# A change to a kernel

A Trainium2 kernel in raw Bass. Each change is traced through the code before it is run; then its result is given, and at the end why.

## The inputs

From the reference program:

~~~python
D_MODEL = 1024
BATCH = 1
SEQ = 1024
DEPTH = 1
D_FF = 2816
POOL_WIDTH = D_MODEL // 2
POOL_WINDOWS = (2, 4, 8, 16)
N_POOL_GROUPS = len(POOL_WINDOWS)
POOL_GROUP = POOL_WIDTH // N_POOL_GROUPS
N_SB_HEADS = 8
SB_HEAD_DIM = 64
SB_WIDTH = N_SB_HEADS * SB_HEAD_DIM
Q_BLOCK = 128
IN_WIDTH = POOL_WIDTH + 3 * SB_WIDTH + 2 * D_MODEL
RMS_EPS = 1e-6
kernel_name = "macaron_pool_stickbreaking_gated_hybrid"
_drawn_inputs = setup_inputs
def setup_inputs(seed: int = 0) -> dict:
    key = jax.random.key(seed)
    ks = jax.random.split(key, 20)
    f32 = jnp.float32
    def w(k, shape, fan_in):
        return jax.random.normal(k, shape, f32) * (fan_in ** -0.5)
    def gain(k, shape):
        return 1.0 + 0.05 * jax.random.normal(k, shape, f32)
    L = DEPTH
    return {
        "x": jax.random.normal(ks[0], (BATCH, SEQ, D_MODEL), f32),
        "ffn1_norm": gain(ks[1], (L, D_MODEL)),
        "ffn1_w_gate_up": w(ks[2], (L, D_MODEL, 2 * D_FF), D_MODEL),
        "ffn1_w_down": w(ks[3], (L, D_FF, D_MODEL), D_FF),
        "mix_norm": gain(ks[4], (L, D_MODEL)),
        "w_in": w(ks[5], (L, D_MODEL, IN_WIDTH), D_MODEL),
        "pool_w_group": w(ks[6], (L, N_POOL_GROUPS, POOL_GROUP, POOL_GROUP), POOL_GROUP),
        "pool_scale": gain(ks[7], (L, POOL_WIDTH)),
        "w_branch_pool": w(ks[8], (L, POOL_WIDTH, D_MODEL), POOL_WIDTH),
        "w_branch_attn": w(ks[9], (L, SB_WIDTH, D_MODEL), SB_WIDTH),
        "w_out": w(ks[10], (L, D_MODEL, D_MODEL), D_MODEL),
        "ffn2_norm": gain(ks[11], (L, D_MODEL)),
        "ffn2_w_gate_up": w(ks[12], (L, D_MODEL, 2 * D_FF), D_MODEL),
        "ffn2_w_down": w(ks[13], (L, D_FF, D_MODEL), D_FF),
        "final_norm": gain(ks[14], (D_MODEL,)),
    }
def setup_inputs(seed=0):
    import zlib
    import numpy as np
    out = dict(_drawn_inputs(seed))
    spreads = {}
    factors = {'pool_scale': 2.817, 'ffn2_norm': 3.247}
    for name, (base, spread) in spreads.items():
        noise = np.random.default_rng([zlib.crc32(name.encode()), seed]).standard_normal(out[name].shape)
        drawn = base * np.exp(spread * noise) if base else spread * noise
        out[name] = __import__('jax').numpy.asarray(drawn.astype(out[name].dtype))
    for name, factor in factors.items():
        out[name] = (out[name] * factor).astype(out[name].dtype)
    return out
~~~

## The kernel

This version passes the check below. Parts that the changes do not touch are left out, as marked.

~~~python
from contextlib import ExitStack
import concourse.bass as bass
from concourse import mybir
P = 128
SEQ, DM, DFF = 1024, 1024, 2816
PW, SBW, HD = 512, 512, 64
WINDOWS = (2, 4, 8, 16)
EPS = 1e-6
KT = DM // P
NT = SEQ // P
HALF = SEQ // 2
FT = DFF // P
PAIRS = FT // 2
BR = PW // P
QSCALE = float(HD) ** -0.5
PAD = max(WINDOWS)
TA = NT // 2
# ... lines 18 to 24 left out
Q_GATE = Q_QK + 4
Q_C = Q_GATE + KT
Q_N3 = Q_C + KT // 2
# ... lines 28 to 33 left out
U_C = U_GATE + KT
# ... lines 35 to 37 left out
D_C = D_F1 + PAIRS
D_F2 = D_C + KT // 2
A_F1, A_C, A_F2 = 2 * D_F1, 2 * D_C, 2 * D_F2
def quad_of(g):
# ... lines 42 to 51 left out
    if g < U_F2:
        return Q_C + (g - U_C) // 2
# ... lines 54 to 66 left out
STEPS = attention_steps()
NS = len(STEPS)
def carry_ops(x):
    return 0 if x["last"] else (1 if x["first"] or not x["diag"] else 2)
CARRIES = [sum(carry_ops(x) for x in STEPS[:s]) for s in range(NS + 1)]
GROUPS = [sum(x["last"] for x in STEPS[:s]) for s in range(NS + 1)]
# ... lines 73 to 79 left out
def macaron_layer(nc, x, ffn1_norm, ffn1_w_gate_up, ffn1_w_down, mix_norm, w_in, pool_w_group, pool_scale,
# ... lines 81 to 86 left out
    with ctx:
# ... lines 88 to 98 left out
        def o_part(u, pair, th, rows=slice(0, P)):
# ... lines 100 to 102 left out
        w_raw = at("w_raw", [P, 2, 2, KT, P], f32, R0)
# ... lines 104 to 112 left out
        mean_sq = at("mean_sq", [P, 4, NT], f32, o + 192)
        rstd = at("rstd", [P, 4, NT], f32, o + 320)
        pscale = at("pscale", [P, len(WINDOWS)], f32, o + 448)
        mean_eps = at("mean_eps", [P, 4, NT], f32, o + 480)
# ... lines 117 to 120 left out
        h = at("h", [P, NT, DM], f32, X0)
        o = X0 + NT * DM * FB
# ... lines 123 to 127 left out
        prod = at("prod", [P, SEQ], f32, o + 40960)
# ... lines 129 to 132 left out
        sg = at("sg", [P, 2, HALF], f32, o + 45056)
        xn = at("xn", [P, 2, DM], f32, o + 49152)
        sg2 = at("sg2", [P, 2, HALF], f32, o + 49152)
# ... lines 136 to 139 left out
        yp_hi = at("yp_hi", [P, BR, SEQ], f32r, X0 + 16384)
        yp_lo = at("yp_lo", [P, BR, SEQ], f32r, X0 + 32768)
# ... lines 142 to 150 left out
        a_lo = at("a_lo", [P, 2, HALF], f32r, o + 28672)
        ost_hi = at("ost_hi", [P, HALF], f32r, o + 32768)
        ost_lo = at("ost_lo", [P, HALF], f32r, o + 34816)
        gst = at("gst", [P, 2, HALF], f32, o + 36864)
        XP = PAD + SEQ
        xpad = at("xpad", [P, 2, XP], f32, o)
        s_a = at("s_a", [P, XP], f32, o + 2 * XP * FB)
        s_b = at("s_b", [P, XP], f32, o + 3 * XP * FB)
        o += 4 * XP * FB
        y_hi = at("y_hi", [P, 2, SEQ], f32r, o)
        y_lo = at("y_lo", [P, 2, SEQ], f32r, o + 8192)
        wg_raw = at("wg_raw", [P, 4, P], f32, o + 16384)
        pst = at("pst", [P, 4, HALF], f32, o)
        assert o + 18432 <= nc.sbuf_usable_end and X0 + 32768 + 57344 <= nc.sbuf_usable_end
        bank = ctx.enter_context(nc.psum_tensor("bank", [P, 8, HALF], f32))
        h_dram = nc.dram_tensor("h_dram", (NT, P, DM), f32, kind="Internal").ap()
        kv_dram = nc.dram_tensor("kv_dram", (2, 2, P, 3 * SEQ), f32, kind="Internal").ap()
        o_dram = nc.dram_tensor("o_dram", (2, BR, P, SEQ), f32, kind="Internal").ap()
        g_dram = nc.dram_tensor("g_dram", (KT, 2, P, 3, HALF), f32, kind="Internal").ap()
        def sem(name):
            return ctx.enter_context(nc.semaphore(name))
        x_in = [sem(f"x_in{t}") for t in range(NT)]
        gain_in = sem("gain_in")
        raw_in = [sem(f"raw_in{i}") for i in range(2)]
        wd_in = sem("wd_in")
        pool_in = sem("pool_in")
        pair_in = [sem(f"pair_in{i}") for i in range(2)]
        branch_in = sem("branch_in")
        h_in = sem("h_in")
        gt_in = [sem(f"gt_in{i}") for i in range(2)]
        h_sp = sem("h_sp")
        v_sp = sem("v_sp")
        qk_sp = [sem(f"qk_sp{i}") for i in range(2)]
        y_sp = [sem(f"y_sp{b}") for b in range(4)]
        o_sp = sem("o_sp")
        g_sp = [sem(f"g_sp{i}") for i in range(2)]
        out_sp = [sem(f"out_sp{i}") for i in range(2)]
        const_set = sem("const_set")
        pos_set = sem("pos_set")
        half_set = sem("half_set")
        mix_set = sem("mix_set")
        whi = sem("whi")
        wlo = sem("wlo")
        wpiece = sem("wpiece")
        wdhi = sem("wdhi")
        wdlo = sem("wdlo")
        wghi = sem("wghi")
        wglo = sem("wglo")
        acc_ready = sem("acc_ready")
        acc_free = [sem(f"acc_free{b}") for b in range(4)]
        d_ready = sem("d_ready")
        d_free = sem("d_free")
        ms_ok = sem("ms_ok")
        eps_ok = sem("eps_ok")
        rstd_ok = sem("rstd_ok")
        xn_ok = sem("xn_ok")
        uhi = sem("uhi")
        tr_ready = sem("tr_ready")
        tr_free = sem("tr_free")
        sig_ok = sem("sig_ok")
        gated = sem("gated")
        mix_ok = sem("mix_ok")
        ahi_t = sem("ahi_t")
        alo_t = sem("alo_t")
# ... lines 215 to 234 left out
        o_last = sem("o_last")
# ... lines 236 to 249 left out
        def _(sp_):
            def load_unit(g, a_src, b_src):
                dst = w_raw[:, g_slot(g)]
                if not (isinstance(g, int) and g < 2):
# ... lines 254 to 260 left out
            def unit(g, par, a_src, b_src):
                parity[0] = par
                load_unit(g, a_src, b_src)
            def load_wd(d, src):
                if not (isinstance(d, int) and d == 0):
# ... lines 266 to 268 left out
            def load_gain(k):
                if k:
                    sp_.wait_ge(xn_ok, NT * k)
                if k == 2:
                    sp_.wait_ge(acc_ready, 4 * Q_B)
                sp_.dma_start(gain[:, :], gains[k].partition_broadcast(P).rearrange("p o n -> p (o n)")).then_inc(gain_in, 16)
            def gate_up(which, g, par, t):
                unit(g, par, gu_dram[which][:, 0, :, t, :], gu_dram[which][:, 1, :, t, :])
# ... lines 277 to 281 left out
            for t in range(2, NT):
# ... lines 283 to 296 left out
            for t in range(NT):
                sp_.wait_ge(d_free, AHEAD + 16 * NORM_D[1] + 2 * t + 2)
                sp_.dma_start(h_dram[t], h[:, t, :]).then_inc(h_sp, 16)
            sp_.wait_ge(xn_ok, 2 * NT)
            sp_.wait_ge(uhi, 2 * 2 * NT)
            for b in range(4):
                sp_.wait_ge(acc_free[b], Q_N2 + NQ)
            sp_.wait_ge(tr_free, 2 * 2 * (NT - TA))
# ... lines 305 to 308 left out
            def pool_branch_unit(u):
# ... lines 310 to 312 left out
                for ab in range(2):
                    t = 4 * u + 2 * ab
                    sp_.dma_start(w_raw[:, g % 2, ab].rearrange("p (k t) f -> p k t f", t=2),
                                  bp_cols[:, :, t:t + 2, :]).then_inc(raw_in[g % 2], 16)
            def spill_v():
                for b in range(4):
                    sp_.wait_ge(acc_free[b], Q_V[0] + 1)
# ... lines 320 to 322 left out
            def spill_qk(m):
                for b in range(4):
                    sp_.wait_ge(acc_free[b], Q_QK + m + 1)
                for part, t_ in ((0, qk_hi), (1, qk_lo)):
                    sp_.dma_start(kv_dram[part, m, :, 0:2 * SEQ], t_[:, m, :].bitcast(f32)).then_inc(qk_sp[m], 16)
            def spill_pool_branch(m):
                for b in range(4):
                    sp_.wait_ge(acc_free[b], Q_B + m + 1)
# ... lines 331 to 347 left out
            def load_branch_unit(j):
# ... lines 349 to 351 left out
                for k in range(0, BR, 2):
                    sp_.dma_start(w_raw[:, g % 2, 0, k:k + 2, :], ba_cols[:, k:k + 2, j, :]).then_inc(raw_in[g % 2], 16)
            def gate_place(th):
                return w_raw[:, th].rearrange("p a k f -> p (a k f)")[:, BR * P:]
            def load_gates(j, th):
                if j:
                    sp_.wait_ge(mix_ok, 2 * (j - 1) + th + 1)
                sp_.dma_start(gate_place(th), g_dram[j, th].rearrange("p a n -> p (a n)")).then_inc(gt_in[th], 16)
            def load_outputs():
                sp_.wait_ge(acc_ready, 4 * (Q_C - 1) + 2)
                sp_.wait_ge(o_sp, AHEAD + 32 * (2 * GROUPS[NS] - 1))
                for part, u in ((0, u_hi), (1, u_lo)):
# ... lines 364 to 367 left out
                    sp_.dma_start(o_part(u, 1, 1, slice(0, P // 2)).bitcast(f32),
                                  o_dram[part, 1, 0:P // 2, HALF:]).then_inc(branch_in, 16)
            for it in range(2):
                for s in range(NS + 2):
# ... lines 372 to 377 left out
                    if s and s % FILL == 0:
                        fb = s // FILL - 1
                        j, b = 4 * it + fb // 4, fb % 4
                        sp_.wait_ge(acc_free[b], Q_GATE + j + 1)
                        sp_.dma_start(g_dram[j, b // 2, :, b % 2, :], gst[:, fb % 2, :]).then_inc(g_sp[fb % 2], 16)
                    if s >= 2 and STEPS[s - 2]["last"] and not (it == 1 and s == NS + 1):
                        x_ = STEPS[s - 2]
                        pair = 2 * (1 - it) + x_["slot"]
                        rows = slice(64 * x_["e"], 64 * x_["e"] + 64)
                        cols = slice(x_["qc"] * HALF, (x_["qc"] + 1) * HALF)
# ... lines 388 to 390 left out
                    if it == 0 and s >= 2 and (s - 1) % (NS // 2) == 0:
                        slot = (s - 1) // (NS // 2) - 1
                        if slot == 0:
                            sp_.wait_ge(v_sp, 64)
                        sp_.wait_ge(qk_sp[slot], 32)
                        sp_.wait_ge(pv_ok, (slot + 1) * NS // 2)
                        for part, qk_, v_ in ((0, qk_hi, v_hi), (1, qk_lo, v_lo)):
                            sp_.dma_start(qk_[:, slot, :].bitcast(f32),
                                          kv_dram[part, slot, :, 0:2 * SEQ]).then_inc(pair_in[slot], 16)
                            sp_.dma_start(v_[:, slot, :].bitcast(f32),
                                          kv_dram[part, slot, :, 2 * SEQ:]).then_inc(pair_in[slot], 16)
                    if it == 1 and s == 3 * GUNIT + PIECES + 3:
                        sp_.wait_ge(whi, U_C + 1)
                        sp_.wait_ge(wlo, U_C + 1)
                        for b in range(4):
                            sp_.wait_ge(y_sp[b], 16 * KT // 2)
                        for b in range(2):
                            sp_.wait_ge(g_sp[b], AHEAD + GBANKS // 2 * 16)
                        for th in range(2):
                            load_gates(0, th)
                        load_outputs()
            load_branch_unit(2)
            for b in range(2):
                sp_.wait_ge(g_sp[b], AHEAD + 2 * GBANKS // 2 * 16)
            sp_.wait_ge(pv_ok, 2 * NS)
            sp_.wait_ge(olo, AHEAD + 2 * GROUPS[NS])
            load_wd(D_C, wd_rows[1][:, 0])
            load_branch_unit(3)
# ... lines 419 to 427 stand in the diff
                if j >= 2 and j + 2 < KT:
                    load_branch_unit(j + 2)
                for th in range(2):
                    load_gates(j + 1, th)
                if j % 2:
                    load_wd(D_C + (j + 1) // 2, wd_rows[1][:, (j + 1) // 2])
            for t in range(2):
                sp_.wait_ge(mix_ok, 2 * (KT - 1) + t + 1)
                gate_up(1, U_F2 + t, t, t)
            load_wd(D_F2, wd_rows[2][:, 0])
            with sp_.Fori(0, PAIRS - 1) as i:
                gate_up(1, U_F2 + 2 * i + 2, 0, 2 * i + 2)
                gate_up(1, U_F2 + 2 * i + 3, 1, 2 * i + 3)
                load_wd(D_F2 + i + 1, wd_rows[2][:, i + 1])
            load_gain(3)
            for t in range(NT):
                sp_.wait_ge(xn_ok, 3 * NT + t + 1)
                sp_.dma_start(out_rows[t], xn[:, t % 2, :]).then_inc(out_sp[t % 2], 16)
            for i in range(2):
                sp_.wait_ge(out_sp[i], NT // 2 * 16)
        @block.tensor
        def _(pe):
            def wait_bank(b, q):
                if not (isinstance(q, int) and q == 0):
                    pe.wait_ge(acc_free[b], q)
            def transposes(k, t):
                pe.wait_ge(xn_ok, NT * k + t + 1)
                if t == TA:
                    pe.wait_ge(d_free, AHEAD + 16 * (NORM_D[k] + 1 if k else 0))
                if t >= TA + 2:
                    pe.wait_ge(tr_free, 2 * (NT - TA) * k + 2 * (t - 2 - TA) + 2)
                for j in range(2):
# ... lines 460 to 462 left out
                    for n in range(4):
                        last = nc.tensor.transpose(bank[:, b, n * P:(n + 1) * P],
                                                   xn[:, t % 2, (4 * j + n) * P:(4 * j + n + 1) * P], ident[:, :])
                    last.then_inc(acc_ready if t < TA else tr_ready, 1)
# ... lines 467 to 474 left out
            def unit_quad(g, par, q, fresh=None):
# ... lines 476 to 480 left out
                for b in range(4):
                    th, ab = b // 2, b % 2
                    wait_bank(b, q)
                    cols = slice(th * HALF, (th + 1) * HALF)
                    parts = 1
                    if fresh is not None and th == 0:
                        parts = (NT - TA) // 2
                    elif fresh is not None and ab == 0:
                        pe.wait_ge(tr_free, 2 * (NT - TA) * (fresh + 1))
                    for part in range(parts):
                        n = 3 * KT // parts
                        last = products(bank[:, b, :], par, ab, lambda kt: u_hi[:, kt, cols],
                                        lambda kt: u_lo[:, kt, cols], part=(part * n, (part + 1) * n))
                        if parts > 1:
                            if part == parts - 1:
                                last.then_inc(acc_ready, 1)
                            transposes(fresh, TA + parts * b + part)
                    if parts == 1:
                        last.then_inc(acc_ready, 1)
            def down_tile(d, o, ft):
# ... lines 501 to 503 left out
                toks, cols = slice(t * P, (t + 1) * P), slice(dh * HALF, (dh + 1) * HALF)
                for p in range(3):
                    last = nc.tensor.matmul(bank[:, 4 + o % 4, :], (act_lo if p == 1 else act_hi)[:, ft, toks],
# ... lines 507 to 510 left out
            def down(d, outputs):
                for o in outputs:
                    if o == 0:
                        pe.wait_ge(alo_t, 2 * d + 1)
# ... lines 515 to 518 left out
                        pe.wait_ge(alo_t, 2 * d + 2)
# ... lines 520 to 522 left out
            def down_then_norm(d, k):
                for t in range(NT):
# ... lines 525 to 539 left out
            def v_quad(m):
# ... lines 541 to 543 left out
                for b in range(4):
                    wait_bank(b, q)
                    for t in (2 * b, 2 * b + 1):
                        toks = slice(t * P, (t + 1) * P)
                        for n in range(3 * KT):
                            kt, p = n // 3, n % 3
                            last = nc.tensor.matmul(
                                bank[:, b, (t % 2) * 256:(t % 2) * 256 + 256], (u_lo if p == 1 else u_hi)[:, kt, toks],
                                (w_lo if p == 2 else w_hi)[:, g % 2, :, kt, :], start=n == 0, stop=n == 3 * KT - 1)
                    last.then_inc(acc_ready, 1)
            def group_quad(m):
                pe.wait_ge(ylo, 2 * m + 2)
                pe.wait_ge(wglo, 1)
                for b in range(4):
                    th, ab = b // 2, b % 2
                    wait_bank(b, Q_G[m])
                    cols = slice(th * HALF, (th + 1) * HALF)
                    nc.tensor.matmul(bank[:, b, :], wg_hi[:, 2 * m + ab, :], y_hi[:, ab, cols], start=True, stop=False)
                    nc.tensor.matmul(bank[:, b, :], wg_hi[:, 2 * m + ab, :], y_lo[:, ab, cols], start=False, stop=False)
                    nc.tensor.matmul(bank[:, b, :], wg_lo[:, 2 * m + ab, :], y_hi[:, ab, cols],
                                     start=False, stop=True).then_inc(acc_ready, 1)
            def branch_sum(b, weights, rhs_hi, rhs_lo):
                for n in range(3 * BR):
                    kt, p = n // 3, n % 3
                    last = nc.tensor.matmul(bank[:, b, :], weights(w_lo if p == 2 else w_hi, kt),
                                            (rhs_lo if p == 1 else rhs_hi)(kt), start=n == 0, stop=n == 3 * BR - 1)
                last.then_inc(acc_ready, 1)
            def pool_branch_quad(m):
# ... lines 572 to 577 left out
                for b in range(4):
                    wait_bank(b, Q_B + m)
                    cols = slice(b // 2 * HALF, (b // 2 + 1) * HALF)
# ... lines 581 to 590 left out
            def logits(s, i, x_):
# ... lines 592 to 595 left out
                rows = slice(64 * x_["e"], 64 * x_["e"] + 64)
                keys = slice(SEQ + x_["kb"] * P, SEQ + (x_["kb"] + 1) * P)
                qs = slice(x_["q0"], (x_["qc"] + 1) * HALF)
                dst = bank[:, 4 + s % 3, x_["c0"]:HALF]
# ... lines 600 to 604 left out
                if x_["diag"]:
                    last = nc.tensor.matmul(bank[:, 4 + s % 3, x_["c0"]:x_["c0"] + P], ident_r[:, :], not_before[:, :],
                                            start=False, stop=True, skip_group_check=True)
                last.then_inc(z_ok, 1)
            def subtract_sums(s, i, x_):
                pe.wait_ge(splo, NS * i + s + 1)
                b, c0 = 4 + s % 3, x_["c0"]
                nc.tensor.matmul(bank[:, b, c0:HALF], neg_tri[:, :], sp_hi[:, s % 2, c0:HALF], start=False,
                                 stop=False, skip_group_check=True)
                last = nc.tensor.matmul(bank[:, b, c0:HALF], neg_tri[:, :], sp_lo[:, s % 2, c0:HALF], start=False,
                                        stop=x_["first"], skip_group_check=True)
                if not x_["first"]:
                    pe.wait_ge(clo, PASSED[NS] * i + PASSED[s])
                    c1 = c0 + P if x_["diag"] else c0
                    nc.tensor.matmul(bank[:, b, c1:HALF], neg_ones[:, :], carry_hi[:, c1:HALF], start=False,
                                     stop=False, skip_group_check=True)
                    last = nc.tensor.matmul(bank[:, b, c1:HALF], neg_ones[:, :], carry_lo[:, c1:HALF], start=False,
                                            stop=True, skip_group_check=True)
                last.then_inc(t_ok, 1)
            def weigh(s, i, x_):
# ... lines 625 to 627 left out
                dst = bank[:, 7, x_["c0"]:HALF]
                keys = slice(x_["kb"] * P, (x_["kb"] + 1) * P)
# ... lines 630 to 634 left out
            def gate_part(s, i):
# ... lines 636 to 642 left out
                    wait_bank(b, Q_GATE + 4 * i + j)
                cols = slice(th * HALF, (th + 1) * HALF)
                n = 3 * KT // FILL
                last = products(bank[:, b, :], j % 2, ab, lambda kt: u_hi[:, kt, cols],
                                lambda kt: u_lo[:, kt, cols], part=(part * n, (part + 1) * n))
                if part == FILL - 1:
                    last.then_inc(acc_ready, 1)
            pe.wait_ge(mix_set, 4)
            for b in range(4):
                wait_bank(b, Q_GATE)
            with pe.Fori(0, 2) as i:
                logits(0, i, STEPS[0])
                logits(1, i, STEPS[1])
                for s in range(NS + 1):
                    if s < NS:
                        gate_part(s, i)
                    if s + 2 < NS:
                        logits(s + 2, i, STEPS[s + 2])
                    if s < NS:
                        subtract_sums(s, i, STEPS[s])
                    if s:
                        weigh(s - 1, i, STEPS[s - 1])
            def branch_tile(j, par, i):
                pe.wait_ge(whi, U_C + j + 1)
                pe.wait_ge(wlo, U_C + j + 1)
# ... lines 668 to 677 stand in the diff
            branch_tile(1, 1, 0)
            with pe.Fori(1, KT // 2) as i:
                branch_tile(2 * i, 0, i)
                down(D_C + i - 1, range(16))
                branch_tile(2 * i + 1, 1, i)
            down_then_norm(D_C + KT // 2 - 1, 2)
            swiglu(U_F2, Q_F2, D_F2, 2)
            down(D_F2 + PAIRS - 1, range(16))
        @block.scalar
        def _(act):
            def split_hi(g, par, q_free):
                act.wait_ge(raw_in[par], 32 * (g // 2 + 1) if isinstance(g, int) else g_raw(g))
                if q_free is not None:
                    act.wait_ge(acc_ready, 4 * (q_free + 1))
                nc.scalar.activation(w_hi[:, par], w_raw[:, par], ACT.Copy).then_inc(whi, 1)
            def g_raw(pair_count):
                return pair_count
            def split_loop(units_before, par, q_free):
                act.wait_ge(raw_in[par], 32 * (units_before + 1))
                act.wait_ge(acc_ready, 4 * (q_free + 1))
                nc.scalar.activation(w_hi[:, par], w_raw[:, par], ACT.Copy).then_inc(whi, 1)
            def split_static(g):
                split_loop_or_first = None if g < 2 else quad_of(g - 2)
                split_hi(g, g % 2, split_loop_or_first)
            def split_branch(par, units_before, done):
                act.wait_ge(raw_in[par], 32 * (units_before + 1))
                act.wait_ge(acc_ready, 4 * Q_C + done)
                nc.scalar.activation(w_hi[:, par, 0, 0:BR], w_raw[:, par, 0, 0:BR], ACT.Copy).then_inc(whi, 1)
            def split_down(d):
                act.wait_ge(wd_in, 16 * (d + 1))
                if not (isinstance(d, int) and d == 0):
                    act.wait_ge(d_ready, AHEAD + 16 * d)
                nc.scalar.activation(wd_hi[:, :, :], wd_raw[:, :, :], ACT.Copy).then_inc(wdhi, 1)
            def wait_transposed(k, t, j):
                if t < TA:
                    act.wait_ge(acc_ready, 4 * NORM_Q[k] + 2 * t + j + 1)
                else:
                    act.wait_ge(tr_ready, 2 * (NT - TA) * k + 2 * (t - TA) + j + 1)
# ... lines 716 to 726 left out
            def take_hi(k, t):
                for j in range(2):
                    b = 2 * (t % 2) + j + (4 if t >= TA else 0)
                    wait_transposed(k, t, j)
                    nc.scalar.activation(u_hi[:, 4 * j:4 * j + 4, t * P:(t + 1) * P],
                                         bank[:, b, :].rearrange("p (n c) -> p n c", n=4), ACT.Copy).then_inc(uhi, 1)
            def norm(k):
                taken = 0
                for t in range(NT + 2):
# ... lines 736 to 740 left out
                    if t < NT:
# ... lines 742 to 747 left out
            def silu(n, q):
                for th in range(2):
                    act.wait_ge(acc_ready, 4 * q + 2 * th + 1)
                    act.wait_ge(acc_free[2 * th + 1], q)
                    nc.scalar.activation(sg[:, th, :], bank[:, 2 * th, :], ACT.Silu).then_inc(acc_free[2 * th], 1)
            def split_tile(n, slot, d, q=None, mixed=None):
                if q is not None:
                    act.wait_ge(acc_free[1], q + 1)
                    act.wait_ge(acc_free[3], q + 1)
                else:
                    act.wait_ge(mix_ok, mixed)
                if not (isinstance(d, int) and d == 0):
                    act.wait_ge(d_ready, AHEAD + 16 * d)
                nc.scalar.activation(act_hi[:, slot, :], prod[:, :], ACT.Copy).then_inc(ahi_t, 1)
            def swiglu(g0, q0, d0, n0, end):
                half = g0 // 2
# ... lines 764 to 766 left out
                split_loop(half + 1, 0, q0)
                silu(n0 + 1, q0 + 1)
                def pair(i, more):
                    split_tile(n0 + 2 * i - 1, 1, d0 + i - 1, q=q0 + 2 * i - 1)
                    split_loop(half + i, 1, q0 + 2 * i - 1)
# ... lines 772 to 774 left out
                    if more:
                        split_loop(half + i + 1, 0, q0 + 2 * i)
# ... lines 777 to 790 left out
            def take_v(m):
                for b in range(4):
                    if b == 0:
                        if m == 0:
                            act.wait_ge(h_sp, NT * 16)
                        else:
                            act.wait_ge(v_sp, 64)
                    act.wait_ge(acc_ready, 4 * Q_V[m] + b + 1)
                    v = v_hi[:, :, 2 * b * P:(2 * b + 2) * P].rearrange("p s (t c) -> p t s c", t=2)
                    nc.scalar.activation(v, bank[:, b, :].rearrange("p (t s c) -> p t s c", t=2, s=2),
                                         ACT.Copy).then_inc(ev_hi, 1)
            def take_qk(m):
                for b in range(4):
# ... lines 804 to 806 left out
                    act.wait_ge(acc_ready, 4 * (Q_QK + m) + b + 1)
                    c = ab * SEQ + th * HALF
                    nc.scalar.activation(qk_hi[:, m % 2, c:c + HALF], bank[:, b, :], ACT.Copy,
                                         scale=1.0 if ab else QSCALE).then_inc(ev_hi, 1)
            def take_pool(m):
                for b in range(4):
# ... lines 813 to 817 left out
                    act.wait_ge(acc_ready, 4 * Q_P[m] + b + 1)
                    nc.scalar.activation(xpad[:, ab, PAD + th * HALF:PAD + (th + 1) * HALF], bank[:, b, :],
                                         ACT.Copy).then_inc(acc_free[b], 1)
            def pool_hi(m):
                for ab in range(2):
                    act.wait_ge(sum_ok, 2 * m + ab + 1)
                    if m == 1:
                        act.wait_ge(acc_ready, 4 * (Q_G[0] + 1))
                    nc.scalar.activation(y_hi[:, ab, :], (s_a if ab else s_b)[:, PAD:], ACT.Copy).then_inc(yhi, 1)
            def take_group(m):
                for b in range(4):
                    g, th = 2 * m + b % 2, b // 2
                    act.wait_ge(acc_ready, 4 * Q_G[m] + b + 1)
                    nc.scalar.activation(yp_hi[:, g, th * HALF:(th + 1) * HALF], bank[:, b, :], ACT.Copy,
                                         scale=pscale[:, g:g + 1]).then_inc(ev_hi, 1)
            def stage_pool_branch(m):
                for b in range(4):
                    act.wait_ge(acc_ready, 4 * (Q_B + m) + b + 1)
                    if m:
                        act.wait_ge(y_sp[b], 16 * m)
                    nc.scalar.activation(pst[:, b, :], bank[:, b, :], ACT.Copy).then_inc(acc_free[b], 1)
# ... lines 839 to 866 left out
            def softplus_tail(s, i, x_):
# ... lines 868 to 872 left out
                nc.scalar.activation(t, bank[:, 4 + s % 3, x_["c0"]:HALF], ACT.Abs).then_inc(abs_ok, 1)
# ... lines 874 to 877 left out
            def weights(s, i, x_):
                act.wait_ge(t_ok, NS * i + s + 1)
                if s >= 2:
                    act.wait_ge(pv_ok, NS * i + s - 1)
                logits = bank[:, 4 + s % 3, x_["c0"]:HALF]
                nc.scalar.activation(a_hi[:, s % 2, x_["c0"]:HALF], logits, ACT.Exp)
                nc.scalar.activation(a[:, s % 2, x_["c0"]:HALF], logits, ACT.Exp).then_inc(a_ok, 1)
            def split_piece(j, piece, i):
                par = (j + 1) % 2
                if piece == 0:
                    act.wait_ge(raw_in[par], 32 * ((U_GATE + j + 1) // 2 + 2 * i + 1))
                    act.wait_ge(acc_ready, 4 * (Q_GATE + 4 * i + j))
                ab, kts = 2 * piece // PIECES, slice(KT // 2 * (piece % 2), KT // 2 * (piece % 2 + 1))
                nc.scalar.activation(w_hi[:, par, ab, kts, :], w_raw[:, par, ab, kts, :],
                                     ACT.Copy).then_inc(whi if piece == PIECES - 1 else wpiece, 1)
            def stage_gate(fb, i):
                b = fb % 4
                act.wait_ge(acc_ready, 4 * (Q_GATE + 4 * i + fb // 4) + b + 1)
                if fb < 2:
                    act.wait_ge(g_sp[fb % 2], AHEAD + 16 * (GBANKS // 2) * i)
                else:
                    act.wait_ge(g_sp[fb % 2], AHEAD + 16 * (GBANKS // 2) * i + 16 * (fb // 2))
                nc.scalar.activation(gst[:, fb % 2, :], bank[:, b, :], ACT.Copy).then_inc(acc_free[b], 1)
            with act.Fori(0, 2) as i:
                softplus_tail(0, i, STEPS[0])
                softplus_tail(1, i, STEPS[1])
                for s in range(NS + 1):
                    if s and s % FILL == 0:
# ... lines 906 to 915 stand in the diff
                    if not (isinstance(j, int) and j == 0):
                        act.wait_ge(mix_ok, 2 * j + th - 1)
                    logits = w_raw[:, th].rearrange("p a k f -> p (a k f)")[:, BR * P:BR * P + 2 * HALF]
                    nc.scalar.activation((sg2 if th else sg)[:, :, :], logits.rearrange("p (a n) -> p a n", a=2),
                                         ACT.Sigmoid).then_inc(sig_ok, 1)
            act.wait_ge(pv_ok, 2 * NS)
            for b in range(2):
                act.wait_ge(g_sp[b], AHEAD + 16 * GBANKS)
            act.wait_ge(o_sp, AHEAD + 32 * (2 * GROUPS[NS] - 1))
            act.wait_ge(o_last, 2)
            half = U_C // 2
            split_branch(1, half, 0)
            sigmoids(0)
            split_branch(0, half + 1, 2)
            split_tile(A_C, 0, D_C, mixed=2)
            split_down(D_C)
            sigmoids(1)
            def branch_pair(i, more):
                split_tile(A_C + 2 * i - 1, 1, D_C + i - 1, mixed=4 * i)
                split_branch(1, half + i, 4 * i)
# ... lines 936 to 944 stand in the diff
            split_tile(A_C + KT - 1, 1, D_C + KT // 2 - 1, mixed=2 * KT)
            norm(2)
            split_static(U_F2 + 1)
            swiglu(U_F2, Q_F2, D_F2, A_F2, end=True)
            norm(3)
        @block.vector
        def _(dve):
            def split(par, count, q_free):
                dve.wait_ge(whi, count)
                if q_free is not None:
                    dve.wait_ge(acc_ready, 4 * (q_free + 1))
                nc.vector.tensor_tensor(flat(w_lo[:, par]), flat(w_raw[:, par]), flat(w_hi[:, par]).bitcast(f32),
                                        ALU.subtract).then_inc(wlo, 1)
            def split_branch(par, count):
                dve.wait_ge(whi, count)
                dst, raw, hi = (flat(w[:, par, 0, 0:BR]) for w in (w_lo, w_raw, w_hi))
                nc.vector.tensor_tensor(dst, raw, hi.bitcast(f32), ALU.subtract).then_inc(wlo, 1)
            def flat(ap):
                return ap.rearrange("p a k f -> p (a k f)") if len(ap.shape) == 4 else ap.rearrange("p k f -> p (k f)")
            def split_static(g):
                split(g % 2, g + 1, None if g < 2 else quad_of(g - 2))
            def split_down(d):
                dve.wait_ge(wdhi, d + 1)
                nc.vector.tensor_tensor(wd_lo[:, :, :].rearrange("p a n -> p (a n)"),
                                        wd_raw[:, :, :].rearrange("p a n -> p (a n)"),
                                        wd_hi[:, :, :].rearrange("p a n -> p (a n)").bitcast(f32),
                                        ALU.subtract).then_inc(wdlo, 1)
            def scale_rows(k, t):
                n = NT * k + t
# ... lines 974 to 976 left out
                nc.vector.scalar_tensor_tensor(out=xn[:, t % 2, :], in0=h[:, t, :], scalar=rstd[:, k, t:t + 1],
                                               in1=gain[:, :], op0=ALU.mult, op1=ALU.mult).then_inc(xn_ok, 1)
            def take_lo(k, t):
                for j in range(2):
                    b = 2 * (t % 2) + j + (4 if t >= TA else 0)
                    dve.wait_ge(uhi, 2 * NT * k + 2 * t + j + 1)
                    cols = slice(t * P, (t + 1) * P)
                    nc.vector.tensor_tensor(u_lo[:, 4 * j:4 * j + 4, cols],
                                            bank[:, b, :].rearrange("p (n c) -> p n c", n=4),
                                            u_hi[:, 4 * j:4 * j + 4, cols].bitcast(f32),
                                            ALU.subtract).then_inc(acc_free[b] if t < TA else tr_free, 1)
            def add_down(d, o, factor):
# ... lines 989 to 991 left out
                nc.vector.scalar_tensor_tensor(out=dst, in0=bank[:, 4 + o % 4, :], scalar=factor, in1=dst,
                                               op0=ALU.mult, op1=ALU.add).then_inc(d_free, 1)
            def norm(k, factor=None):
                taken = 0
                for t in range(NT + 3):
                    if t < NT and k:
# ... lines 998 to 1004 left out
                    if 1 <= t <= NT:
# ... lines 1006 to 1011 left out
            def gate_product(n, q):
                dve.wait_ge(alo_t, n)
                for th in range(2):
                    dve.wait_ge(acc_free[2 * th], q + 1)
                    dve.wait_ge(acc_ready, 4 * q + 2 * th + 2)
                    nc.vector.tensor_tensor(prod[:, th * HALF:(th + 1) * HALF], sg[:, th, :],
                                            bank[:, 2 * th + 1, :], ALU.mult).then_inc(acc_free[2 * th + 1], 1)
            def split_tile(n, slot):
                dve.wait_ge(ahi_t, n + 1)
                nc.vector.tensor_tensor(act_lo[:, slot, :], prod[:, :], act_hi[:, slot, :].bitcast(f32),
                                        ALU.subtract).then_inc(alo_t, 1)
# ... lines 1023 to 1064 left out
            def take_v(m):
                for b in range(4):
                    hi_taken()
                    for s in range(2):
                        cols = slice(2 * b * P, (2 * b + 2) * P)
                        last = nc.vector.tensor_tensor(
                            v_lo[:, s, cols].rearrange("p (t c) -> p t c", t=2),
                            bank[:, b, :].rearrange("p (t s c) -> p t s c", t=2, s=2)[:, :, s],
                            v_hi[:, s, cols].rearrange("p (t c) -> p t c", t=2).bitcast(f32), ALU.subtract)
                    last.then_inc(acc_free[b], 1)
            def take_qk(m):
                for b in range(4):
# ... lines 1077 to 1079 left out
                    nc.vector.scalar_tensor_tensor(
                        out=qk_lo[:, m % 2, c:c + HALF], in0=bank[:, b, :], scalar=1.0 if ab else QSCALE,
                        in1=qk_hi[:, m % 2, c:c + HALF].bitcast(f32), op0=ALU.mult,
                        op1=ALU.subtract).then_inc(acc_free[b], 1)
            def take_group(m):
                for b in range(4):
                    hi_taken()
                    g, th = 2 * m + b % 2, b // 2
                    cols = slice(th * HALF, (th + 1) * HALF)
                    nc.vector.scalar_tensor_tensor(
                        out=yp_lo[:, g, cols], in0=bank[:, b, :], scalar=pscale[:, g:g + 1],
                        in1=yp_hi[:, g, cols].bitcast(f32), op0=ALU.mult, op1=ALU.subtract).then_inc(acc_free[b], 1)
# ... lines 1092 to 1097 left out
            def pool_tile(m, ab):
                gi = 2 * m + ab
                w = WINDOWS[gi]
                for b in (ab, 2 + ab):
                    dve.wait_ge(acc_free[b], Q_P[m] + 1)
# ... lines 1103 to 1105 left out
                while width < w:
                    lo = 2 * width - 1
                    link(nc.vector.tensor_tensor(dst[:, lo:XP], src[:, lo:XP], src[:, lo - width:XP - width], ALU.add))
                    src, dst, width = dst[:, :], (s_b if dst is s_a else s_a), 2 * width
                link(nc.vector.scalar_tensor_tensor(out=src[:, PAD:PAD + w], in0=src[:, PAD:PAD + w], scalar=float(w),
                                                    in1=pos_r[:, 0:w], op0=ALU.mult, op1=ALU.mult))
                nc.vector.scalar_tensor_tensor(out=dst[:, PAD:XP], in0=src[:, PAD:XP], scalar=1.0 / w,
                                               in1=xpad[:, ab, PAD:XP], op0=ALU.mult, op1=ALU.subtract).then_inc(sum_ok, 1)
# ... lines 1114 to 1144 left out
            def softplus(s, i, x_):
                t = sp[:, s % 3, x_["c0"]:HALF]
                dve.wait_ge(ln_ok, NS * i + s + 1)
                nc.vector.scalar_tensor_tensor(out=t, in0=bank[:, 4 + s % 3, x_["c0"]:HALF], scalar=0.0, in1=t,
                                               op0=ALU.max, op1=ALU.add).then_inc(sp_ok, 1)
            def split_sp(s, i, x_):
# ... lines 1151 to 1153 left out
                cols = slice(x_["c0"], HALF)
# ... lines 1155 to 1171 left out
            def take_o(s, i, x_):
                n = GROUPS[s + 1]
                rows = slice(64 * x_["e"], 64 * x_["e"] + 64)
                dve.wait_ge(pv_ok, NS * i + s + 1)
                dve.wait_ge(o_sp, AHEAD + 32 * (GROUPS[NS] * i + n - 1))
                nc.vector.tensor_copy(ost_hi[rows, :], bank[rows, 7, :]).then_inc(ohi, 1)
                dve.wait_ge(ohi, GROUPS[NS] * i + n)
                nc.vector.tensor_tensor(ost_lo[rows, :], bank[rows, 7, :], ost_hi[rows, :].bitcast(f32),
                                        ALU.subtract).then_inc(olo, 1)
            def split_piece(j, piece, i):
                par = (j + 1) % 2
                if piece < PIECES - 1:
                    dve.wait_ge(wpiece, (PIECES - 1) * (4 * i + j) + piece + 1)
                else:
                    dve.wait_ge(whi, U_GATE + 4 * i + j + 2)
                ab, kts = 2 * piece // PIECES, slice(KT // 2 * (piece % 2), KT // 2 * (piece % 2 + 1))
                last = nc.vector.tensor_tensor(flat(w_lo[:, par, ab, kts, :]), flat(w_raw[:, par, ab, kts, :]),
                                               flat(w_hi[:, par, ab, kts, :]).bitcast(f32), ALU.subtract)
                if piece == PIECES - 1:
                    last.then_inc(wlo, 1)
            with dve.Fori(0, 2) as i:
                for s in range(2):
                    softplus(s, i, STEPS[s])
                    split_sp(s, i, STEPS[s])
                for s in range(NS + 1):
                    if 2 <= s % GUNIT <= PIECES + 1:
                        split_piece(s // GUNIT, s % GUNIT - 2, i)
                    if s < NS:
                        if not STEPS[s]["last"]:
                            split_carry(s, i, STEPS[s])
                        split_a(s, i, STEPS[s])
                    if s >= 1 and STEPS[s - 1]["last"]:
                        take_o(s - 1, i, STEPS[s - 1])
                    if s + 2 < NS:
                        softplus(s + 2, i, STEPS[s + 2])
                        split_sp(s + 2, i, STEPS[s + 2])
            dve.wait_ge(olo, AHEAD + 2 * GROUPS[NS])
            dve.wait_ge(acc_ready, 4 * (Q_C - 1) + 2)
# ... lines 1210 to 1253 stand in the diff
            split_tile(A_C + KT - 1, 1)
            norm(2, 1.0)
            split_static(U_F2 + 1)
            swiglu(U_F2, Q_F2, D_F2, A_F2, end=True)
            norm(3, 0.5)
        @block.gpsimd
        def _(pool):
            def norm_rows(k):
                for t in range(NT):
                    n = NT * k + t
                    pool.wait_ge(ms_ok, n + 1)
                    nc.gpsimd.tensor_scalar(mean_eps[:, k, t:t + 1], mean_sq[:, k, t:t + 1], EPS, None,
                                            ALU.add).then_inc(eps_ok, 1)
                    pool.wait_ge(eps_ok, n + 1)
                    if n == 0:
                        pool.wait_ge(half_set, 1)
                    nc.gpsimd.tensor_tensor(rstd[:, k, t:t + 1], mean_eps[:, k, t:t + 1], minus_half[:, :],
                                            ALU.pow).then_inc(rstd_ok, 1)
            for ahead in (d_free, d_ready, olo, o_sp, *pair_in, *g_sp):
                pool.sem_inc(ahead, AHEAD)
            nc.gpsimd.iota(pos_i[:, :], pattern=[[1, PAD]], base=1, channel_multiplier=0).then_inc(pos_set, 1)
            nc.gpsimd.memset(minus_half[:, :], -0.5).then_inc(half_set, 1)
            nc.gpsimd.memset(zeros_f[:, :], 0.0).then_inc(const_set, 1)
            nc.gpsimd.memset(ones_f[:, :], -1.0).then_inc(const_set, 1)
            pool.wait_ge(const_set, 2)
# ... lines 1279 to 1286 left out
            pool.wait_ge(h_sp, NT * 16)
# ... lines 1288 to 1291 left out
            def carry_on(s, i, x_):
# ... lines 1293 to 1300 left out
                if not x_["first"]:
                    pool.wait_ge(carry_ok, CARRIES[NS] * i + CARRIES[s])
                    nc.gpsimd.tensor_tensor(carry[:, c1:HALF], carry[:, c1:HALF], sp[:, s % 3, c1:HALF],
                                            ALU.add).then_inc(carry_ok, 1)
            for i in range(2):
                for s in range(NS):
                    if not STEPS[s]["last"]:
                        carry_on(s, i, STEPS[s])
# ... lines 1309 to 1330 left out
~~~

## The check

Each version is built for the chip and then run in the instruction-level simulator with its race detector on. The run must end, and the outputs must be finite and agree with the reference within bounds. A version can fail by a data race, a semaphore race, a deadlock, NaN or inf, wrong values, a read of memory that it has not written, or a refusal by the build. The simulator fills memory that was never written with NaN and refuses most reads of bytes that still belong to an earlier tile.

## Change 1, to the kernel above

~~~diff
--- before.py
+++ after.py
@@ -419,9 +419,9 @@
             sp_.wait_ge(h_sp, NT * 16)
             def load_h(ts):
                 sp_.dma_start(h[:, ts, :], h_dram[ts].rearrange("t p n -> p t n")).then_inc(h_in, 16)
-            load_h(slice(0, NT // 2))
             for th in range(2):
                 load_gates(1, th)
+            load_h(slice(0, NT // 2))
             load_h(slice(NT // 2, NT))
             load_gain(2)
             for j in range(1, KT - 1):
@@ -668,10 +668,11 @@
                 for th in range(2):
                     b = 2 * par + th
                     wait_bank(b, Q_C + i)
+                    if th == 1 and isinstance(j, int) and j == 0:
+                        pe.wait_ge(o_last, 2)
                     branch_sum(b, lambda w, kt: w[:, par, 0, kt, :],
                                lambda kt: o_part(u_hi, kt, th), lambda kt: o_part(u_lo, kt, th))
             pe.wait_ge(branch_in, 2 * 5 * 16)
-            pe.wait_ge(o_last, 2)
             pe.wait_ge(a_ok, 2 * NS)
             pe.wait_ge(olo, AHEAD + 2 * GROUPS[NS])
             branch_tile(0, 0, 0)
@@ -906,10 +907,10 @@
                         stage_gate(s // FILL - 1, i)
                     if 1 <= s % GUNIT <= PIECES:
                         split_piece(s // GUNIT, s % GUNIT - 1, i)
+                    if s < NS:
+                        weights(s, i, STEPS[s])
                     if s + 2 < NS:
                         softplus_tail(s + 2, i, STEPS[s + 2])
-                    if s < NS:
-                        weights(s, i, STEPS[s])
             def sigmoids(j):
                 for th in range(2):
                     act.wait_ge(gt_in[th], 16 * (j + 1))
@@ -936,9 +937,9 @@
                 sigmoids(2 * i)
                 if more:
                     split_branch(0, half + i + 1, 4 * i + 2)
+                sigmoids(2 * i + 1)
                 split_tile(A_C + 2 * i, 0, D_C + i, mixed=4 * i + 2)
                 split_down(D_C + i)
-                sigmoids(2 * i + 1)
             with act.Fori(1, KT // 2 - 1) as i:
                 branch_pair(i, True)
             branch_pair(KT // 2 - 1, False)
@@ -1210,44 +1211,53 @@
             head = slice(P // 2, P)
             for u, part in ((u_hi, ost_hi), (u_lo, ost_lo)):
                 nc.vector.tensor_copy(o_part(u, 1, 1, head), part[head, :].bitcast(f32)).then_inc(o_last, 1)
-            def gate_branches(i, par, halves=range(2)):
-                j = 2 * i + par
-                for th in halves:
-                    gates = sg2 if th else sg
-                    dve.wait_ge(sig_ok, 2 * j + th + 1)
-                    pool_out = w_raw[:, th].rearrange("p a k f -> p (a k f)")[:, BR * P + 2 * HALF:]
-                    nc.vector.tensor_tensor(gates[:, 0, :], gates[:, 0, :], pool_out, ALU.mult).then_inc(gated, 1)
-                for th in halves:
-                    gates = sg2 if th else sg
-                    b = 2 * par + th
-                    dve.wait_ge(acc_ready, 4 * Q_C + 2 * j + th + 1)
-                    nc.vector.tensor_tensor(gates[:, 1, :], gates[:, 1, :], bank[:, b, :],
-                                            ALU.mult).then_inc(acc_free[b], 1)
-                    dve.wait_ge(gated, 2 * j + th + 1)
-                    dve.wait_ge(acc_free[b], Q_C + i + 1)
-                    if not (isinstance(j, int) and j == 0):
-                        dve.wait_ge(alo_t, A_C + j)
-                    nc.vector.tensor_tensor(prod[:, th * HALF:(th + 1) * HALF], gates[:, 0, :], gates[:, 1, :],
-                                            ALU.add).then_inc(mix_ok, 1)
+            def gate_pool(i, par, th):
+                gates, j = sg2 if th else sg, 2 * i + par
+                dve.wait_ge(sig_ok, 2 * j + th + 1)
+                pool_out = w_raw[:, th].rearrange("p a k f -> p (a k f)")[:, BR * P + 2 * HALF:]
+                nc.vector.tensor_tensor(gates[:, 0, :], gates[:, 0, :], pool_out, ALU.mult).then_inc(gated, 1)
+            def gate_attention(i, par, th):
+                gates, j = sg2 if th else sg, 2 * i + par
+                b = 2 * par + th
+                dve.wait_ge(acc_ready, 4 * Q_C + 2 * j + th + 1)
+                nc.vector.tensor_tensor(gates[:, 1, :], gates[:, 1, :], bank[:, b, :], ALU.mult).then_inc(acc_free[b], 1)
+                dve.wait_ge(gated, 2 * j + th + 1)
+                dve.wait_ge(acc_free[b], Q_C + i + 1)
+                if not (isinstance(j, int) and j == 0):
+                    dve.wait_ge(alo_t, A_C + j)
+                nc.vector.tensor_tensor(prod[:, th * HALF:(th + 1) * HALF], gates[:, 0, :], gates[:, 1, :],
+                                        ALU.add).then_inc(mix_ok, 1)
             split_branch(1, U_C + 2)
-            gate_branches(0, 0)
+            for th in range(2):
+                gate_pool(0, 0, th)
+            for th in range(2):
+                gate_attention(0, 0, th)
             split_branch(0, U_C + 3)
             split_tile(A_C, 0)
             split_down(D_C)
-            gate_branches(0, 1)
-            dve.wait_ge(h_in, 32)
+            for th in range(2):
+                gate_pool(0, 1, th)
+            for th in range(2):
+                gate_attention(0, 1, th)
+            dve.wait_ge(h_in, 16)
             def branch_pair(i, more):
                 split_tile(A_C + 2 * i - 1, 1)
                 split_branch(1, U_C + 2 * i + 2)
                 for o in range(16):
                     if o in (4, 8):
-                        gate_branches(i, 0, (o // 4 - 1,))
+                        gate_pool(i, 0, o // 4 - 1)
+                        gate_attention(i, 0, o // 4 - 1)
+                    if o in (12, 14):
+                        gate_pool(i, 1, o // 2 - 6)
+                    if o == NT:
+                        dve.wait_ge(h_in, 32)
                     if o == 9 and more:
                         split_branch(0, U_C + 2 * i + 3)
                     add_down(D_C + i - 1, o, 1.0)
                 split_tile(A_C + 2 * i, 0)
+                gate_attention(i, 1, 0)
                 split_down(D_C + i)
-                gate_branches(i, 1)
+                gate_attention(i, 1, 1)
             with dve.Fori(1, KT // 2 - 1) as i:
                 branch_pair(i, True)
             branch_pair(KT // 2 - 1, False)
~~~

### Trace

1. The diff, in order.
   - SP: `load_h(slice(0, NT // 2))` moves below the two `load_gates(1, th)`. It touches `h`, `h_in`, `gt_in` and `mix_ok`.
   - PE: `wait_ge(o_last, 2)` moves from before `branch_tile(0, 0, 0)` to before its `th == 1` sum. It touches banks 0 and 1, `u_hi` and `u_lo`.
   - ACT attention loop: `weights(s)` moves ahead of `softplus_tail(s + 2)`. It touches banks 4 to 6, `a` and `a_hi`.
   - ACT `branch_pair`: `sigmoids(2 * i + 1)` moves ahead of `split_tile` and `split_down`. It touches `sg`, `sg2`, `sig_ok` and `mix_ok`.
   - DVE: `gate_branches` becomes `gate_pool` and `gate_attention`, with the odd-j `gate_pool` calls of `branch_pair` moved into the add_down loop. `wait_ge(h_in, 32)` becomes 16 before the loop and 32 at `o == NT`.

2. The `h` loads on SP. Could the moved load hang the queue? `load_gates(1, 0)` waits for `mix_ok` 1 and `load_gates(1, 1)` for 2. DVE produces both in the `gate_attention(0, 0, th)` calls, which stand before `dve.wait_ge(h_in, 16)` and read no `h`. So SP gets past the gates and reaches the `h` loads, and no cycle forms here.

3. What is in flight afterwards. The added and context lines read `load_h(slice(0, NT // 2))` and then `load_h(slice(NT // 2, NT))`. Each is a single `dma_start` with `.then_inc(h_in, 16)`. `load_h` contains no wait and none stands between the calls. DMA A (h tiles 0 to 3) and DMA B (h tiles 4 to 7) are therefore both in flight on one semaphore.

4. The waits on `h_in`. In the old code, DVE waited once, for 32. That is the whole sum, so it could be met only when both DMAs had finished. The new code has `dve.wait_ge(h_in, 16)` and later `dve.wait_ge(h_in, 32)`. Does 16 mean that A has landed? The Trainium skill's page on DMA says that a DMA's increments are counted per SDMA engine, that completion is not FIFO per issuing queue, and that with two DMAs in flight on one semaphore the earlier threshold can be filled by the later DMA's early increments. For example, 10 engines of A plus 6 of B give 16, with parts of tiles 0 to 3 still stale.

5. What follows the wait. `branch_pair(1, True)` runs `add_down(D_C, 0, 1.0)`, whose `scalar_tensor_tensor` has `in1=dst` and `out=dst`. The lines naming `dst` are left out, but the wait stands there for `h`, and the 32 wait at `o == NT` = 8 fits o = 2t + dh with tile 4 first at o = 8. Is any other wait a cover for A? Between `h_in` 16 and o = 0 stand only the splits, with `ahi_t` and `whi`; neither is raised by A. Nothing printed orders A's completion before B's issue, so the 16 threshold can be met by increments of either DMA. This one stays open as a fault on `h_in`.

6. The `o_last` move on PE. What do the two DVE tensor_copies write? `o_part(u, 1, 1, head)`: pair 1, th 1, partitions 64 to 127. The th = 0 sum reads `o_part(u_hi, kt, 0)`, another th. Before the th = 1 sum, `isinstance(j, int) and j == 0` holds for `branch_tile(0, 0, 0)`, so `o_last` 2 is awaited exactly there. Later tiles follow in PE's order. Covered.

7. The ACT swap in the attention loop. Does `weights(s)` need something that `softplus_tail(s + 2)` enables? It waits for `t_ok` s + 1. PE's `subtract_sums(s)` waits for `splo` s + 1, which DVE raises in `split_sp(s)`, one of the pair for s = 0, 1 or made in trip s - 2. For s = 0: `softplus_tail(0)` and `(1)` precede the loop. For s = 5: `softplus_tail(5)` ran in trip 3. The carry needs `clo` from `split_carry` of s - 1, which precedes on DVE. `weights` also needs `pv_ok` s - 1, from `weigh(s - 2)`, which PE issues in its trip s - 1, before `subtract_sums(s)`'s successors. At the last trip, s = NS, neither runs. Bank 4 + s % 3 differs from bank 4 + (s + 2) % 3. No circular wait appears in the printed lines; the head of `softplus_tail` is left out.

8. ACT `branch_pair`. `sigmoids(2i + 1)` needs `gt_in` 16(2i + 2) and `mix_ok` 4i + 1 + th. For i = 1, that is 5 and 6, from `gate_attention(1, 0, 0)` at o = 4 and `gate_attention(1, 0, 1)` at o = 8, before the `gate_pool(1, 1, 0)` at o = 12, which waits for `sig_ok` 7. The later `split_tile(..., mixed=4i + 2)` also needs only 6. SP's `load_gates(2i + 1, th)` needs the same 5 and 6. The `split_branch(0)` in front needs `acc_ready` 4 Q_C + 4i + 2, given by `branch_tile(2i)`. Its order against DVE's split at o = 9 is unchanged. No cycle.

9. The DVE split functions. `gated` runs in order 2j + th + 1: for i = 1, values 5, 6, 7, 8 at o = 4, 8, 12, 14, and `gate_attention` waits for its own value. `alo_t` A_C + 3 for j = 3 comes from `split_tile(A_C + 2, 0)`, directly ahead of `gate_attention(1, 1, 0)`. Overwriting `prod` therefore follows its last reader. Rewriting `sg` in `gate_pool(i, 1, 0)` follows the sigmoid, which itself waited for the j = 2i mix. For i = 3, `more` is False and only the o = 9 split drops out. `split_down(D_C + i)` between the two attention halves waits for `wdhi`; ACT reaches it after `split_tile` with mixed 4i + 2, already met by o = 8. Sound, and the operands stay SBUF or one PSUM input each.

10. Weighing. No hang, shape or space trouble shows in steps 6 to 9. The fault in steps 3 to 5 is structural: two unordered DMAs raise `h_in`, and a wait for 16 lies between their totals. A detector of ambiguous waits should meet it on any schedule, ahead of the stale `h` read it permits. The forecast is a semaphore race on `h_in`.

Verdict before the run: it fails with a semaphore race (chance of passing: 5 in 100).

### Result

The version failed with a semaphore race.

~~~text
SemaphoreRace: DVE (I-8534) waits for semaphore $116 h_in >= 16, which can be met by SP (I-497) (incremented it to 16) and also by SP (I-498) (incremented it to 32): on hardware the wait may pass after either.
~~~

## Trying a fix

Steps 3 to 5 found this fault: I-497 and I-498 are the two `load_h` DMAs, and DVE's I-8534 is `dve.wait_ge(h_in, 16)`. Each half needs its own count. A second semaphore supplies it without serialising the loads or restoring the wait for 32.

~~~diff
--- before.py
+++ after.py
@@ -178,4 +178,5 @@
         branch_in = sem("branch_in")
         h_in = sem("h_in")
+        h_rest = sem("h_rest")
         gt_in = [sem(f"gt_in{i}") for i in range(2)]
         h_sp = sem("h_sp")
@@ -418,10 +419,10 @@
             load_branch_unit(3)
             sp_.wait_ge(h_sp, NT * 16)
-            def load_h(ts):
-                sp_.dma_start(h[:, ts, :], h_dram[ts].rearrange("t p n -> p t n")).then_inc(h_in, 16)
+            def load_h(ts, done):
+                sp_.dma_start(h[:, ts, :], h_dram[ts].rearrange("t p n -> p t n")).then_inc(done, 16)
             for th in range(2):
                 load_gates(1, th)
-            load_h(slice(0, NT // 2))
-            load_h(slice(NT // 2, NT))
+            load_h(slice(0, NT // 2), h_in)
+            load_h(slice(NT // 2, NT), h_rest)
             load_gain(2)
             for j in range(1, KT - 1):
@@ -1251,5 +1252,5 @@
                         gate_pool(i, 1, o // 2 - 6)
                     if o == NT:
-                        dve.wait_ge(h_in, 32)
+                        dve.wait_ge(h_rest, 16)
                     if o == 9 and more:
                         split_branch(0, U_C + 2 * i + 3)
~~~

Each semaphore now receives one DMA's 16, so either wait passes only after its own half has landed. The wait on `h_rest` repeats in later trips and stays met. One more semaphore is the only new resource. The remaining risk lies in left-out lines: the order in which `add_down` takes tiles of `h`, and the head of `softplus_tail` after the swap with `weights`. The printed waits show no cycle, so a pass is likely. Chance of passing: 77 in 100.

The patched version passed the check.

The pass confirms that 16 on `h_in` and 16 on `h_rest` each answer to one load; the patched version was not run on a chip. The patch cures the fault and adds no order: both loads can still be in flight together, and all five moves of change 1 stay. The two risks that the forecast placed in left-out lines, `add_down` and `softplus_tail`, brought no failure.

## Why change 1 failed

A wait for part of a semaphore's total names one DMA only if the other DMA's increments are ordered after that wait, or after the increments that it counts. Neither held here. The old single `dve.wait_ge(h_in, 32)` took the whole sum, which needs both DMAs complete; that protected the same two unordered loads in the passing kernel.

On a chip. The Trainium skill's DMA page states that two in-flight DMAs sharing a semaphore can fill an earlier threshold with the later one's early completions, and reports stale reads on trn2. Stale `h` tiles here: not run.

The trace in hindsight. The forecast was right, and by the real cause. Steps 3 to 5 decided it, and they hold. Recounted: `mix_ok` 5 and 6 at i = 1 are 4i + 1 + th, `sig_ok` 7 is 2j + th + 1 at j = 3, and `load_gates(3, th)` waits for 2(j - 1) + th + 1, also 5 and 6. Step 5 leaned on the left-out lines that define `dst`, step 7 on the left-out head of `softplus_tail`. The patched version keeps the changes of steps 6 to 9, so the check met no fault in them.

To carry over. When a wait for the total of two DMAs on one semaphore is split into a wait for the first part and one for the rest, check that the increments which the first wait does not count are ordered after that wait, or after the increments that it counts. If they are not, add such an order, give each DMA its own semaphore, or keep the wait for the total.
